# Decoder layer with gated convolution, differential attention and a SwiGLU block

A Trainium2 kernel in Tile, and a series of changes to it. Each change is traced through the code, then its result is given.

Most activations are kept transposed, features on partitions and 512 tokens along the free dimension. Weights stream in as `raw` tiles, are split into float32r high and low parts, and `mm3` accumulates three products per tile into one-bank PSUM tiles of tag `mm`. A list `steps` drives the main loop: `ensure` loads three steps ahead and splits two ahead, callbacks in `at` run before a step's matmuls, and the queue `bg` spreads the VectorE convolution taps over several steps. The pools `regA` and `regB` give each tag one slot, reused phase after phase, and Tile orders readers and writers and releases a slot after its tile's last access. After the main loop the last down projection runs in two token halves, each followed by the final RMS norm and the output DMAs.

## The reference

~~~python
import math
import jax, jax.numpy as jnp
from jax import lax
import numpy as np
D_MODEL = 2048
BATCH = 1
SEQ = 512
DEPTH = 1
CONV_WIDTH = D_MODEL // 2
ATTN_WIDTH = D_MODEL - CONV_WIDTH
DIFF_HEAD_DIM = 64
V_HEAD_DIM = 2 * DIFF_HEAD_DIM
N_DIFF_HEADS = ATTN_WIDTH // V_HEAD_DIM
CONV_KERNEL = 31
D_FF = -(-8 * D_MODEL // (3 * 256)) * 256
IN_WIDTH = 2 * CONV_WIDTH + 3 * ATTN_WIDTH
Q_BLOCK = 128
EPS = 1e-6
LN_EPS = 1e-5
kernel_name = "hymba_conformer_conv_diff_attn_swiglu"
def rmsnorm(x, g):
    xf = x.astype(jnp.float32)
    y = xf * lax.rsqrt(jnp.mean(xf * xf, axis=-1, keepdims=True) + EPS)
    return (y * g.astype(jnp.float32)).astype(x.dtype)
def conformer_conv(u, w_dw, b_dw, ln_g, ln_b):
    a, gate = jnp.split(u, 2, axis=-1)
    h = a * jax.nn.sigmoid(gate)
    h = jnp.pad(h, ((0, 0), (CONV_KERNEL - 1, 0), (0, 0)))
    h = lax.conv_general_dilated(
        h, w_dw[:, None, :], window_strides=(1,), padding='VALID',
        dimension_numbers=('NWC', 'WIO', 'NWC'),
        feature_group_count=CONV_WIDTH) + b_dw
    hf = h.astype(jnp.float32)
    mu = jnp.mean(hf, axis=-1, keepdims=True)
    var = jnp.mean(jnp.square(hf - mu), axis=-1, keepdims=True)
    hf = (hf - mu) * lax.rsqrt(var + LN_EPS) * ln_g.astype(jnp.float32) + ln_b.astype(jnp.float32)
    return jax.nn.silu(hf).astype(u.dtype)
def diff_attention(q, k, v, lam):
    seq = q.shape[1]
    scale = DIFF_HEAD_DIM ** -0.5
    outs = []
    for i in range(seq // Q_BLOCK):
        q0 = i * Q_BLOCK
        kend = q0 + Q_BLOCK
        qb = q[:, q0:kend]
        kb = k[:, :kend]
        vb = v[:, :kend]
        s = jnp.einsum('bqhcd,bkhcd->bhcqk', qb, kb).astype(jnp.float32) * scale
        qpos = q0 + jnp.arange(Q_BLOCK)[:, None]
        kpos = jnp.arange(kend)[None, :]
        s = jnp.where(kpos <= qpos, s, -jnp.inf)
        p = jax.nn.softmax(s, axis=-1)
        a = p[:, :, 0] - lam * p[:, :, 1]
        outs.append(jnp.einsum('bhqk,bkhd->bqhd', a.astype(v.dtype), vb))
    return jnp.concatenate(outs, axis=1)
def setup_inputs(seed: int = 0) -> dict:
    key = jax.random.key(seed)
    ks = jax.random.split(key, 20)
    f32 = jnp.float32
    nrm = lambda k, shape, s: jax.random.normal(k, shape, f32) * s
    return {
        "x": nrm(ks[0], (BATCH, SEQ, D_MODEL), 1.0),
        "norm1_g": 1.0 + nrm(ks[1], (DEPTH, D_MODEL), 0.02),
        "w_in": nrm(ks[2], (DEPTH, D_MODEL, IN_WIDTH), D_MODEL ** -0.5),
        "conv_w": nrm(ks[3], (DEPTH, CONV_KERNEL, CONV_WIDTH), CONV_KERNEL ** -0.5),
        "conv_b": nrm(ks[4], (DEPTH, CONV_WIDTH), 0.02),
        "conv_ln_g": 1.0 + nrm(ks[5], (DEPTH, CONV_WIDTH), 0.02),
        "conv_ln_b": nrm(ks[6], (DEPTH, CONV_WIDTH), 0.02),
        "lam_q1": nrm(ks[7], (DEPTH, DIFF_HEAD_DIM), 0.1),
        "lam_k1": nrm(ks[8], (DEPTH, DIFF_HEAD_DIM), 0.1),
        "lam_q2": nrm(ks[9], (DEPTH, DIFF_HEAD_DIM), 0.1),
        "lam_k2": nrm(ks[10], (DEPTH, DIFF_HEAD_DIM), 0.1),
        "subln_g": 1.0 + nrm(ks[11], (DEPTH, V_HEAD_DIM), 0.02),
        "w_out": nrm(ks[12], (DEPTH, D_MODEL, D_MODEL), D_MODEL ** -0.5),
        "norm2_g": 1.0 + nrm(ks[13], (DEPTH, D_MODEL), 0.02),
        "w_gate": nrm(ks[14], (DEPTH, D_MODEL, D_FF), D_MODEL ** -0.5),
        "w_up": nrm(ks[15], (DEPTH, D_MODEL, D_FF), D_MODEL ** -0.5),
        "w_down": nrm(ks[16], (DEPTH, D_FF, D_MODEL), D_FF ** -0.5),
        "final_g": 1.0 + nrm(ks[17], (D_MODEL,), 0.02),
    }
def reference(x, norm1_g, w_in, conv_w, conv_b, conv_ln_g, conv_ln_b,
              lam_q1, lam_k1, lam_q2, lam_k2, subln_g, w_out, norm2_g,
              w_gate, w_up, w_down, final_g):
    B, S, _ = x.shape
    c2 = 2 * CONV_WIDTH
    for l in range(DEPTH):
        lam_init = 0.8 - 0.6 * math.exp(-0.3 * l)
        h = rmsnorm(x, norm1_g[l])
        z = h @ w_in[l]
        u_conv = z[..., :c2]
        q = z[..., c2:c2 + ATTN_WIDTH].reshape(B, S, N_DIFF_HEADS, 2, DIFF_HEAD_DIM)
        k = z[..., c2 + ATTN_WIDTH:c2 + 2 * ATTN_WIDTH].reshape(B, S, N_DIFF_HEADS, 2, DIFF_HEAD_DIM)
        v = z[..., c2 + 2 * ATTN_WIDTH:].reshape(B, S, N_DIFF_HEADS, V_HEAD_DIM)
        conv_out = conformer_conv(u_conv, conv_w[l], conv_b[l], conv_ln_g[l], conv_ln_b[l])
        lam = (jnp.exp(jnp.sum(lam_q1[l].astype(jnp.float32) * lam_k1[l].astype(jnp.float32)))
               - jnp.exp(jnp.sum(lam_q2[l].astype(jnp.float32) * lam_k2[l].astype(jnp.float32)))
               + lam_init)
        o = diff_attention(q, k, v, lam)
        o = rmsnorm(o, subln_g[l]) * (1.0 - lam_init)
        attn_out = o.reshape(B, S, ATTN_WIDTH)
        mix = jnp.concatenate([conv_out, attn_out], axis=-1) @ w_out[l]
        x = x + mix
        h = rmsnorm(x, norm2_g[l])
        x = x + (jax.nn.silu(h @ w_gate[l]) * (h @ w_up[l])) @ w_down[l]
    return rmsnorm(x, final_g)
_first_inputs = setup_inputs
def setup_inputs(seed=0):
    import zlib
    import numpy as np
    out = dict(_first_inputs(seed))
    spreads = {}
    factors = {'norm1_g': 2.815,
     'conv_b': 3.78,
     'conv_ln_g': 5.96,
     'conv_ln_b': 6.963,
     'lam_k1': 3.034,
     'lam_q2': 7.799,
     'lam_k2': 8.0,
     'subln_g': 5.166,
     'norm2_g': 4.402,
     'final_g': 2.836}
    for name, (base, spread) in spreads.items():
        noise = np.random.default_rng([zlib.crc32(name.encode()), seed]).standard_normal(out[name].shape)
        drawn = base * np.exp(spread * noise) if base else spread * noise
        out[name] = __import__('jax').numpy.asarray(drawn.astype(out[name].dtype))
    for name, factor in factors.items():
        out[name] = (out[name] * factor).astype(out[name].dtype)
    return out
_narrow_inputs = setup_inputs
def setup_inputs(seed=0):
    out = dict(_narrow_inputs(seed))
    wider = {'conv_ln_g': 3.1,
     'lam_q1': 12.0,
     'lam_k1': 12.0,
     'lam_k2': 3.31,
     'subln_g': 3.07,
     'final_g': 3.18}
    for name, times in wider.items():
        mean = out[name].mean()
        out[name] = (mean + times * (out[name] - mean)).astype(out[name].dtype)
    return out
_drawn_inputs = setup_inputs
def setup_inputs(seed=0):
    import zlib
    import numpy as np
    out = dict(_drawn_inputs(seed))
    spreads = {}
    factors = {}
    for name, (base, spread) in spreads.items():
        noise = np.random.default_rng([zlib.crc32(name.encode()), seed]).standard_normal(out[name].shape)
        drawn = base * np.exp(spread * noise) if base else spread * noise
        out[name] = __import__('jax').numpy.asarray(drawn.astype(out[name].dtype))
    for name, factor in factors.items():
        out[name] = (out[name] * factor).astype(out[name].dtype)
    return out
~~~

## The kernel

This version passes the check below.

~~~python
from collections import defaultdict, deque
from contextlib import ExitStack
import concourse.bass as bass
import concourse.tile as tile
from concourse import mybir
from concourse.masks import make_identity, make_causal_mask
from concourse._compat import with_exitstack
F32 = mybir.dt.float32
F32R = mybir.dt.float32r
BF16 = mybir.dt.bfloat16
I32 = mybir.dt.int32
AF = mybir.ActivationFunctionType
ALU = mybir.AluOpType
AX = mybir.AxisListType
P = 128
S = 512
TB = S // P
D = 2048
KT = D // P
CW = 1024
CT = CW // P
CK = 31
NH = 8
HD = 64
DFF = 5632
NPAIR = DFF // 256
EPS = 1e-6
LN_EPS = 1e-5
LAM_INIT = 0.8 - 0.6
NEG = -1e30
FF_BLOCKS = [5, 5, 5, 5, 2]
MIX0 = 80
C_G1, C_G2, C_GF, C_CB, C_LG, C_LB, C_SG, C_CW = 0, 16, 32, 48, 56, 64, 72, 73
NPAR = C_CW + CT * CK
@with_exitstack
def decoder_layer(ctx: ExitStack, tc, xT, w_in, w_out, w_gu, w_dn, par, lamv, out):
    nc = tc.nc
    const = ctx.enter_context(tc.tile_pool(name="const", bufs=1))
    regA = ctx.enter_context(tc.tile_pool(name="regA", bufs=1))
    regB = ctx.enter_context(tc.tile_pool(name="regB", bufs=1))
    wts = ctx.enter_context(tc.tile_pool(name="wts", bufs=1))
    small = ctx.enter_context(tc.tile_pool(name="small", bufs=2))
    ps = ctx.enter_context(tc.tile_pool(name="ps", bufs=1, space=bass.MemoryType.PSUM))
    def r32(ap):
        return ap.bitcast(F32)
    def mm_bank():
        return ps.tile([P, 512], F32, tag="mm", bufs=5, name="mm")
    def s_bank():
        return ps.tile([P, 512], F32, tag="s", bufs=2, name="s")
    def t_bank():
        return ps.tile([P, 512], F32, tag="t", bufs=1, name="t")
    def slotB(i, dt=F32):
        return regB.tile([P, 512], dt, tag=f"b{i}", name=f"b{i}")
    def slotA(i, dt=F32R):
        return regA.tile([P, 512], dt, tag=f"a{i}", name=f"a{i}")
    pp = const.tile([P, NPAR], F32, name="pp")
    nc.sync.dma_start(pp, par)
    ident = const.tile([P, P], F32, name="ident")
    make_identity(nc, ident)
    identb = const.tile([P, P], BF16, name="identb")
    make_identity(nc, identb)
    maskb = const.tile([P, P], BF16, name="maskb")
    make_causal_mask(nc, maskb, mask_val=NEG)
    ones = const.tile([P, P], F32, name="ones")
    nc.vector.memset(ones, 1.0)
    ones_cw = const.tile([P, 1], F32, name="ones_cw")
    nc.vector.memset(ones_cw, 1.0 / CW)
    warm = const.tile([P, 1], F32, name="warm")
    nc.scalar.activation(warm, ones[:, :1], AF.Square)
    eps_t = const.tile([P, 1], F32, name="eps_t")
    nc.vector.memset(eps_t, EPS)
    ones_d = const.tile([P, 1], F32, name="ones_d")
    nc.vector.memset(ones_d, 1.0 / D)
    rB = [const.tile([P, S], F32, name=f"rB{i}", tag="rB") for i in range(1)] + [None]
    rt1 = const.tile([P, TB], F32, name="rt1")
    def sq_tile():
        return wts.tile([P, S], F32, tag="sq", bufs=1, name="sq")
    def sum_tile():
        return wts.tile([P, S], F32, tag="sum", bufs=1, name="sum")
    def rsqrt_newton(y, ms, n):
        h = small.tile([P, n], I32, name=f"nh{n}", tag=f"nh{n}")
        nc.vector.tensor_scalar(h, ms.bitcast(I32), 1, None, op0=ALU.logical_shift_right)
        y0 = small.tile([P, n], I32, name=f"ny{n}", tag=f"ny{n}")
        nc.vector.tensor_scalar(y0, h, -1.0, float(0x5F3759DF), op0=ALU.mult, op1=ALU.add)
        cur = y0.bitcast(F32)
        for it in range(3):
            t = small.tile([P, n], F32, name=f"nt{n}", tag=f"nt{n}")
            nc.vector.scalar_tensor_tensor(t, cur, -0.5, cur, op0=ALU.mult, op1=ALU.mult)
            t2 = small.tile([P, n], F32, name=f"nu{n}", tag=f"nu{n}")
            nc.vector.tensor_tensor(t2, t, ms, op=ALU.mult)
            nxt = y if it == 2 else small.tile([P, n], F32, name=f"nz{n}", tag=f"nz{n}")
            nc.vector.scalar_tensor_tensor(nxt, t2, 1.5, cur, op0=ALU.add, op1=ALU.mult)
            cur = nxt
    def row_broadcast(dst, rt, diag):
        d3 = diag.rearrange("p (b t) -> p b t", b=TB)
        nc.vector.tensor_tensor(
            d3,
            ident.unsqueeze(1).to_broadcast([P, TB, P]),
            rt.unsqueeze(2).to_broadcast([P, TB, P]),
            op=ALU.mult,
        )
        b = t_bank()
        nc.tensor.matmul(b, lhsT=ones, rhs=diag, start=True, stop=True)
        nc.scalar.copy(dst, b)
    def rstd_from_colsums(ssum, ones_col, eps, rt):
        b = t_bank()
        for tb in range(TB):
            nc.tensor.matmul(
                b[:, tb : tb + 1], lhsT=ssum[:, tb * P : (tb + 1) * P], rhs=ones_col, start=True, stop=True
            )
        ms = small.tile([P, TB], F32, name="ms", tag="ms")
        nc.vector.tensor_scalar(ms, b[:, :TB], eps, None, op0=ALU.add)
        rsqrt_newton(rt, ms, TB)
    def add_square(eng, acc, src):
        if acc is None:
            new = sum_tile()
            nc.scalar.activation(new, src, AF.Square)
            return new
        sq = sq_tile()
        nc.scalar.activation(sq, src, AF.Square)
        eng.tensor_tensor(acc, acc, sq, op=ALU.add)
        return acc
    def split(hi, lo, src):
        nc.scalar.copy(hi, src)
        nc.vector.tensor_tensor(lo, src, r32(hi), op=ALU.subtract)
    def load(src):
        t = wts.tile([P, 1024], F32, tag="raw", bufs=3, name="raw")
        nc.sync.dma_start(t, src)
        return t
    def split_w(t):
        wh = wts.tile([P, 1024], F32R, tag="wh", bufs=3, name="wh")
        wl = wts.tile([P, 1024], F32R, tag="wl", bufs=3, name="wl")
        split(wh, wl, t)
        return wh, wl
    def mm3(acc, ah, al, bh, bl, first, last):
        nc.tensor.matmul(acc, lhsT=ah, rhs=bh, start=first, stop=False)
        nc.tensor.matmul(acc, lhsT=ah, rhs=bl, start=False, stop=False)
        nc.tensor.matmul(acc, lhsT=al, rhs=bh, start=False, stop=last)
    steps = []
    at = defaultdict(list)
    bg = deque()
    now = [0]
    def later(n, f):
        at[now[0] + n].append(f)
    def feature_group(src, hi, lo, post):
        accs = []
        for kc in range(4):
            for s in range(2):
                def run(wh, wl, kc=kc, s=s):
                    h3 = wh.rearrange("p (k c) -> p k c", k=4)
                    l3 = wl.rearrange("p (k c) -> p k c", k=4)
                    if kc == 0:
                        accs.extend([mm_bank(), mm_bank()])
                    order = [(c, k) for c in range(2) for k in range(4)]
                    if kc == 0:
                        order.sort(key=lambda ck: ck[1])
                    for c, k in order:
                        kt = kc * 4 + k
                        cut = slice(c * P, (c + 1) * P)
                        mm3(
                            accs[s * 2 + c], h3[:, k, cut], l3[:, k, cut], hi[kt], lo[kt], kt == 0, kt == KT - 1
                        )
                last = kc == 3 and s == 1
                steps.append((src(kc, s), run, (lambda: post(accs)) if last else None))
    def block_group(src, n, hi, lo, post, tokens):
        accs = []
        for kc in range(n):
            def run(wh, wl, kc=kc):
                h3 = wh.rearrange("p (k c) -> p k c", k=2)
                l3 = wl.rearrange("p (k c) -> p k c", k=2)
                if kc == 0:
                    accs.extend(mm_bank() for _ in range(4))
                for i in range(4):
                    cut = slice(i * P, (i + 1) * P)
                    for k in range(2):
                        kt = kc * 2 + k
                        if tokens:
                            ops = hi[kt][:, cut], lo[kt][:, cut], h3[:, k], l3[:, k]
                        else:
                            ops = h3[:, k, cut], l3[:, k, cut], hi[kt], lo[kt]
                        mm3(accs[i], *ops, kt == 0, kt == 2 * n - 1)
            steps.append((src(kc), run, (lambda: post(accs)) if kc == n - 1 else None))
    xh = [None] * KT
    xl = [None] * KT
    mixh = [None] * KT
    mixl = [None] * KT
    ssum1 = [None]
    b = t_bank()
    for n in range(6):
        nc.tensor.matmul(b[:, :P], lhsT=ones, rhs=ones, start=True, stop=True)
    xraw = [None] * KT
    def load_xT(kt):
        xraw[kt] = slotB(kt)
        nc.sync.dma_start(xraw[kt], xT[kt])
    def split_xT(kt):
        g = pp[:, C_G1 + kt : C_G1 + kt + 1]
        xh[kt] = slotA(kt)
        xl[kt] = slotA(16 + kt)
        nc.scalar.activation(xh[kt], xraw[kt], AF.Copy, scale=g)
        nc.vector.scalar_tensor_tensor(xl[kt], xraw[kt], g, r32(xh[kt]), op0=ALU.mult, op1=ALU.subtract)
    def square_xT(kt):
        t = xraw[kt]
        nc.scalar.activation(t, t, AF.Square)
        if kt == 1:
            ssum1[0] = sum_tile()
        if kt >= 1:
            prev = xraw[0] if kt == 1 else ssum1[0]
            nc.gpsimd.tensor_tensor(ssum1[0], prev, t, op=ALU.add)
    def finish_rms1():
        rstd_from_colsums(ssum1[0], ones_d, EPS, rt1)
        later(1, lambda: row_broadcast(rB[0], rt1, sq_tile()))
    cacc = [None] * CT
    csum = [None]
    def conv_post(g):
        def post(accs):
            for i in range(2):
                ct = 2 * g + i
                av = slotB(36 + 2 * (g % 2) + i)
                gv = slotB(24 + i)
                nc.vector.tensor_tensor(av, accs[i], rB[0], op=ALU.mult)
                nc.vector.tensor_tensor(gv, accs[2 + i], rB[0], op=ALU.mult)
                nc.scalar.activation(gv, gv, AF.Sigmoid)
                nc.vector.tensor_tensor(av, av, gv, op=ALU.mult)
                cacc[ct] = slotB(ct)
                def tap(d, ct=ct, h=av):
                    j = CK - 1 - d
                    w = pp[:, C_CW + ct * CK + j : C_CW + ct * CK + j + 1]
                    c = cacc[ct]
                    if d == 0:
                        b = pp[:, C_CB + ct : C_CB + ct + 1]
                        nc.vector.tensor_scalar(c, h, w, b, op0=ALU.mult, op1=ALU.add)
                    else:
                        nc.vector.scalar_tensor_tensor(c[:, d:], h[:, : S - d], w, c[:, d:], op0=ALU.mult, op1=ALU.add)
                for j in range(CK):
                    bg.append((0.6, lambda j=j, tap=tap: tap(j)))
                def add_sum(ct=ct):
                    if ct == 1:
                        csum[0] = sum_tile()
                    if ct >= 1:
                        prev = cacc[0] if ct == 1 else csum[0]
                        nc.gpsimd.tensor_tensor(csum[0], prev, cacc[ct], op=ALU.add)
                bg.append((0.0, add_sum))
            if g == 3:
                bg.append((0.0, lambda: later(2, ln_mean)))
        return post
    lnm = [None]
    lnr = [None]
    def ln_mean():
        b = t_bank()
        nc.tensor.matmul(b, lhsT=ones, rhs=csum[0], start=True, stop=True)
        lnm[0] = slotB(46)
        nc.scalar.activation(lnm[0], b, AF.Copy, scale=1.0 / CW)
        csum[0] = None
        for ct in range(CT):
            bg.append((0.6, lambda ct=ct: ln_center(ct)))
        bg.append((0.0, lambda: later(2, ln_rstd)))
    def ln_center(ct):
        nc.vector.tensor_tensor(cacc[ct], cacc[ct], lnm[0], op=ALU.subtract)
        csum[0] = add_square(nc.gpsimd, csum[0], cacc[ct])
    def ln_rstd():
        rt = small.tile([P, TB], F32, name="rtln", tag="rtln")
        rstd_from_colsums(csum[0], ones_cw, LN_EPS, rt)
        later(1, lambda: ln_scale(rt))
    def ln_scale(rt):
        lnr[0] = slotB(47)
        row_broadcast(lnr[0], rt, sq_tile())
        for ct in range(CT):
            bg.append((0.6, lambda ct=ct: ln_out(ct)))
    def ln_out(ct):
        g = pp[:, C_LG + ct : C_LG + ct + 1]
        b = pp[:, C_LB + ct : C_LB + ct + 1]
        nc.vector.scalar_tensor_tensor(cacc[ct], cacc[ct], g, lnr[0], op0=ALU.mult, op1=ALU.mult)
        nc.scalar.activation(cacc[ct], cacc[ct], AF.Silu, bias=b)
    lam = const.tile([P, 1], F32, name="lam")
    def compute_lam():
        lv = slotB(30)[:, : 4 * HD]
        nc.sync.dma_start(lv, lamv.partition_broadcast(P))
        l4 = lv.rearrange("p (a b d) -> p a b d", a=2, b=2)
        pr = slotB(31)[:, : 2 * HD].rearrange("p (a d) -> p a d", a=2)
        nc.vector.tensor_tensor(pr, l4[:, :, 0], l4[:, :, 1], op=ALU.mult)
        sm = small.tile([P, 2], F32, name="lsm", tag="lsm", bufs=1)
        nc.vector.tensor_reduce(sm, pr, axis=AX.X, op=ALU.add)
        ex = small.tile([P, 2], F32, name="lex", tag="lex", bufs=1)
        nc.scalar.activation(ex, sm, AF.Exp)
        nc.vector.tensor_tensor(lam, ex[:, 0:1], ex[:, 1:2], op=ALU.subtract)
        nc.vector.tensor_scalar(lam, lam, LAM_INIT, None, op0=ALU.add)
    vt = {}
    attn = [None] * NH
    def v_post(half):
        def post(accs):
            for tb in range(TB):
                vt[half, tb] = slotB(16 + half * TB + tb)
                nc.scalar.activation(vt[half, tb], accs[tb], AF.Copy, scale=rt1[:, tb : tb + 1])
        return post
    qk = {}
    def qk_post(g):
        def post(accs):
            for i in range(2):
                for j in range(2):
                    t = slotB(24 + 4 * (g % 2) + 2 * j + i)
                    nc.vector.tensor_tensor(t, accs[2 * j + i], rB[0], op=ALU.mult)
                    qk[2 * g + i, j] = t
        return post
    class Head:
        pass
    heads = [Head() for _ in range(NH)]
    def scores(h, qb):
        H = heads[h]
        q, k = qk[h, 0], qk[h, 1]
        kend = (qb + 1) * P
        sb = []
        for c in range(2):
            b = s_bank()
            rows = slice(c * HD, (c + 1) * HD)
            nc.tensor.matmul(b[:, :kend], lhsT=q[rows, qb * P : kend], rhs=k[rows, :kend], start=True, stop=False)
            nc.tensor.matmul(b[:, qb * P : kend], lhsT=identb, rhs=maskb, start=False, stop=True)
            sb.append(b)
        scale = HD**-0.5
        p = []
        sums = small.tile([P, 2], F32, name="sums", tag="sums", bufs=3)
        for c in range(2):
            m = small.tile([P, 1], F32, name="m", tag="m", bufs=4)
            nc.vector.tensor_reduce(m, sb[c][:, :kend], axis=AX.X, op=ALU.max)
            nm = small.tile([P, 1], F32, name="nm", tag="nm", bufs=4)
            nc.vector.tensor_scalar(nm, m, -scale, None, op0=ALU.mult)
            t = slotB(32 + 2 * (qb % 2) + c)
            nc.scalar.activation(t[:, :kend], sb[c][:, :kend], AF.Exp, bias=nm, scale=scale, accum_out=sums[:, c : c + 1])
            p.append(t)
        rs = small.tile([P, 2], F32, name="rs", tag="rs", bufs=3)
        nc.vector.reciprocal(rs, sums)
        r2 = small.tile([P, 1], F32, name="r2", tag="r2", bufs=3)
        nc.vector.tensor_tensor(r2, rs[:, 1:2], lam, op=ALU.mult)
        nc.vector.tensor_scalar(p[1][:, :kend], p[1][:, :kend], r2, None, op0=ALU.mult)
        nc.vector.scalar_tensor_tensor(
            p[0][:, :kend], p[0][:, :kend], rs[:, 0:1], p[1][:, :kend], op0=ALU.mult, op1=ALU.subtract
        )
        H.a = getattr(H, "a", {})
        H.a[qb] = p[0]
    def transpose_a(h, qb):
        H = heads[h]
        b = t_bank()
        for kb in range(qb + 1):
            nc.tensor.transpose(b[:, kb * P : (kb + 1) * P], H.a[qb][:, kb * P : (kb + 1) * P], ident)
        aT = slotB(36 + qb % 2)
        nc.scalar.copy(aT[:, : (qb + 1) * P], b[:, : (qb + 1) * P])
        H.aT = getattr(H, "aT", {})
        H.aT[qb] = aT
    def attend(h, qb):
        H = heads[h]
        b = t_bank()
        half, col = divmod(h, 4)
        for kb in range(qb + 1):
            nc.tensor.matmul(
                b[:, :P],
                lhsT=H.aT[qb][:, kb * P : (kb + 1) * P],
                rhs=vt[half, kb][:, col * P : (col + 1) * P],
                start=kb == 0,
                stop=kb == qb,
            )
        if qb == 0:
            H.o = slotB(38 + h % 2)
            H.oss = small.tile([P, TB], F32, name="oss", tag="oss", bufs=2)
        nc.vector.tensor_copy(H.o[:, qb * P : (qb + 1) * P], b[:, :P])
        junk = wts.tile([P, P], F32, name="junk", tag="junk", bufs=1)
        nc.scalar.activation(junk, b[:, :P], AF.Square, accum_out=H.oss[:, qb : qb + 1])
        if qb == TB - 1:
            ms = small.tile([P, TB], F32, name="ms", tag="ms")
            nc.vector.tensor_scalar(ms, H.oss, 1.0 / P, EPS, op0=ALU.mult, op1=ALU.add)
            rt = small.tile([P, TB], F32, name="rto", tag="rto")
            rsqrt_newton(rt, ms, TB)
            o3 = H.o.rearrange("p (b d) -> p b d", b=TB)
            nc.vector.tensor_tensor(o3, o3, rt.unsqueeze(2).to_broadcast([P, TB, P]), op=ALU.mult)
    def transpose_o(h):
        H = heads[h]
        b = t_bank()
        for qb in range(TB):
            nc.tensor.transpose(b[:, qb * P : (qb + 1) * P], H.o[:, qb * P : (qb + 1) * P], ident)
        attn[h] = slotB(8 + h)
        nc.vector.tensor_scalar(attn[h], b, pp[:, C_SG : C_SG + 1], 1.0 - LAM_INIT, op0=ALU.mult, op1=ALU.mult)
    def mix_split(kt):
        src = cacc[kt] if kt < CT else attn[kt - CT]
        mixh[kt] = slotA(kt)
        mixl[kt] = slotA(16 + kt)
        split(mixh[kt], mixl[kt], src)
    xres = [None] * KT
    ssum2 = [None]
    h2h = [None] * KT
    h2l = [None] * KT
    def load_xres(cb):
        for f in range(4):
            kt = cb * 4 + f
            xres[kt] = slotB(32 + (8 + kt) % 16)
            nc.sync.dma_start(xres[kt], xT[kt])
    def wout_post(cb):
        def post(accs):
            for f in range(4):
                kt = cb * 4 + f
                r = xres[kt]
                nc.vector.tensor_tensor(r, accs[f], r, op=ALU.add)
                g = pp[:, C_G2 + kt : C_G2 + kt + 1]
                h2h[kt] = slotB(kt, F32R)
                h2l[kt] = slotB(16 + kt, F32R)
                nc.scalar.activation(h2h[kt], r, AF.Copy, scale=g)
                nc.vector.scalar_tensor_tensor(h2l[kt], r, g, r32(h2h[kt]), op0=ALU.mult, op1=ALU.subtract)
                ssum2[0] = add_square(nc.vector, ssum2[0], r)
            if cb == 3:
                later(2, finish_rms2)
        return post
    def finish_rms2():
        rt = small.tile([P, TB], F32, name="rt2", tag="rt2")
        rstd_from_colsums(ssum2[0], ones_d, EPS, rt)
        later(1, lambda: rB2(rt))
    def rB2(rt):
        rB[1] = const.tile([P, S], F32, name="rB1", tag="rB")
        row_broadcast(rB[1], rt, sq_tile())
    hidh = {}
    hidl = {}
    def gu_post(pair, slot):
        def post(accs):
            gs, us = [], []
            for i in range(2):
                g = slotA(24 + i, F32)
                u = slotA(26 + i, F32)
                nc.vector.tensor_tensor(g, accs[i], rB[1], op=ALU.mult)
                nc.vector.tensor_tensor(u, accs[2 + i], rB[1], op=ALU.mult)
                nc.scalar.activation(g, g, AF.Silu)
                gs.append(g)
                us.append(u)
            for i in range(2):
                nc.vector.tensor_tensor(us[i], us[i], gs[i], op=ALU.mult)
                hidh[slot + i] = slotA(slot + i)
                hidl[slot + i] = slotA(12 + slot + i)
                split(hidh[slot + i], hidl[slot + i], us[i])
        return post
    def dn_post(cb):
        def post(accs):
            for f in range(4):
                r = xres[cb * 4 + f]
                nc.vector.tensor_tensor(r, accs[f], r, op=ALU.add)
        return post
    for g in range(4):
        feature_group(lambda kc, s, g=g: w_in[0][g, kc, s], xh, xl, conv_post(g))
    block_group(lambda kc: w_in[1][0, kc], 8, xh, xl, v_post(0), True)
    block_group(lambda kc: w_in[1][1, kc], 8, xh, xl, v_post(1), True)
    for g in range(4):
        feature_group(lambda kc, s, g=g: w_in[2][g, kc, s], xh, xl, qk_post(g))
        end = len(steps)
        per = 1 if g < 3 else 2
        for u in range(8):
            h, qb = 2 * g + u // TB, u % TB
            n = end + u // per
            at[n].append(lambda h=h, qb=qb: scores(h, qb))
            at[n + 1].append(lambda h=h, qb=qb: transpose_a(h, qb))
            at[n + 2].append(lambda h=h, qb=qb: attend(h, qb))
            if qb == TB - 1:
                at[n + 3].append(lambda h=h: transpose_o(h))
                if h >= 4:
                    at[max(n + 3, MIX0)].append(lambda h=h: mix_split(CT + h))
    n0 = len(steps)
    assert n0 == MIX0
    for kt in range(CT + 4):
        at[n0 - 6 + 2 * (kt // 4) + kt % 4 // 2].append(lambda kt=kt: mix_split(kt))
    for cb in range(4):
        at[n0 + 8 * cb].append(lambda cb=cb: load_xres(cb))
        block_group(lambda kc, cb=cb: w_out[cb, kc], 8, mixh, mixl, wout_post(cb), False)
    pair0 = 0
    for n_pairs in FF_BLOCKS:
        for i in range(n_pairs):
            feature_group(
                lambda kc, s, pr=pair0 + i: w_gu[s][pr, kc], h2h, h2l, gu_post(pair0 + i, 2 * i)
            )
        if pair0 + n_pairs < NPAIR:
            for cb in range(4):
                block_group(
                    lambda kc, cb=cb, p0=pair0: w_dn[p0 + kc, cb], n_pairs, hidh, hidl, dn_post(cb), False
                )
        pair0 += n_pairs
    n_main = len(steps)
    LOAD_AHEAD, SPLIT_AHEAD = 3, 2
    TAIL = FF_BLOCKS[-1]
    raws, halves = {}, {}
    srcs = [step[0] for step in steps]
    srcs += [w_dn[NPAIR - TAIL + p, cb] for cb in range(4) for p in range(TAIL)]
    def ensure(i, cut=True):
        for j in range(len(raws), min(i + LOAD_AHEAD + 1, len(srcs))):
            raws[j] = load(srcs[j])
        if cut:
            for j in range(len(halves), min(i + SPLIT_AHEAD + 1, len(srcs))):
                halves[j] = split_w(raws[j])
    for n in range(2):
        load_xT(2 * n)
        raw = wts.tile([P, 1024], F32, tag="raw", bufs=3, name="raw")
        wh = wts.tile([P, 1024], F32R, tag="wh", bufs=3, name="wh")
        wl = wts.tile([P, 1024], F32R, tag="wl", bufs=3, name="wl")
        for half in range(2):
            cut = slice(half * 512, (half + 1) * 512)
            nc.sync.dma_start(raw[:, cut], steps[n][0][:, cut])
            if half == 0:
                load_xT(2 * n + 1)
        raws[n], halves[n] = raw, (wh, wl)
    for n in range(2):
        wh, wl = halves[n]
        for half in range(2):
            cut = slice(half * 512, (half + 1) * 512)
            if n == 0:
                split_xT(2 * half)
            split(wh[:, cut], wl[:, cut], raws[n][:, cut])
            if n == 0:
                split_xT(2 * half + 1)
    for kt in range(4, 8):
        load_xT(kt)
        split_xT(kt)
    raws[2] = load(steps[2][0])
    for kt in range(8, 12):
        load_xT(kt)
    raws[3] = load(steps[3][0])
    for kt in range(12, KT):
        load_xT(kt)
    at[1].append(lambda: [split_xT(kt) for kt in range(8, 12)])
    at[2].append(lambda: [split_xT(kt) for kt in range(12, 16)])
    for n in range(4):
        at[1 + n].append(lambda n=n: [square_xT(kt) for kt in range(4 * n, 4 * n + 4)])
    at[6].append(finish_rms1)
    compute_lam()
    for i in range(n_main):
        now[0] = i
        ensure(i)
        for f in at.pop(i, []):
            f()
        _, run, post = steps[i]
        run(*halves[i])
        if post is not None:
            post()
        budget = 3.2
        while bg and budget > 0:
            c, f = bg.popleft()
            f()
            budget -= c
    assert not bg and not at, (len(bg), list(at))
    HS = S // 2
    LATE = 4
    POOL_OUT = (2, 5)
    keep = tc.keep_in_program_order
    warm2 = small.tile([P, 1], F32, name="warm2", tag="warm2")
    sqs = [[sum_tile()], [sq_tile()]]
    tails = {}
    def half_slice(half):
        return slice(half * HS, (half + 1) * HS)
    def tail_weights(cb):
        for p in range(TAIL):
            n = n_main + TAIL * cb + p
            if cb == 0:
                ensure(n - SPLIT_AHEAD)
                wh, wl = (t.rearrange("p (k c) -> p k c", k=2) for t in halves[n])
                tails.update({(cb, 2 * p + k): (wh[:, k], wl[:, k]) for k in range(2)})
                continue
            for k in range(2):
                b = 8 * (cb - 1) + 4 * p + 2 * k
                wh, wl = slotB(b, F32R), slotB(b + 1, F32R)
                split(wh, wl, raws[n][:, k * 512 : (k + 1) * 512])
                tails[cb, 2 * p + k] = wh, wl
    def products(half, kt):
        cut = half_slice(half)
        cb, f = divmod(kt, 4)
        c = slice(f * P, (f + 1) * P)
        acc = mm_bank()
        for k in range(2 * TAIL):
            wh, wl = tails[cb, k]
            mm3(acc[:, :HS], wh[:, c], wl[:, c], hidh[k][:, cut], hidl[k][:, cut], k == 0, k == 2 * TAIL - 1)
        r = xres[kt][:, cut]
        keep(nc.vector.tensor_tensor(r, acc[:, :HS], r, op=ALU.add))
        sq = sqs[half][0][:, :HS] if kt == 0 else slotB(24 + kt % 8)[:, :HS]
        keep(nc.scalar.activation(sq, r, AF.Square))
        if kt >= KT - LATE:
            sqs[half].append(sq)
        elif kt > 0:
            total = sqs[half][0][:, :HS]
            keep(nc.gpsimd.tensor_tensor(total, total, sq, op=ALU.add))
        if kt // 2 in POOL_OUT:
            keep(nc.scalar.activation(r, r, AF.Copy, scale=pp[:, C_GF + kt : C_GF + kt + 1]))
    stats = [None, None]
    def finish(half):
        stat = t_bank()
        for n, t in enumerate(sqs[half]):
            for b in range(2):
                nc.tensor.matmul(
                    stat[:, b : b + 1],
                    lhsT=t[:, b * P : (b + 1) * P],
                    rhs=ones_d,
                    start=n == 0 and b == 0,
                    stop=n == LATE and b == 1,
                )
        f = [small.tile([P, 2], F32, name=f"fin{n}", tag=f"fin{n}") for n in range(5)]
        keep(nc.scalar.activation(f[0], stat[:, :2], AF.Sqrt, bias=eps_t))
        keep(nc.vector.tensor_scalar(f[1], stat[:, :2], EPS, -0.5, op0=ALU.add, op1=ALU.mult))
        keep(nc.vector.reciprocal(f[2], f[0]))
        keep(nc.vector.tensor_tensor(f[3], f[1], f[2], op=ALU.mult))
        keep(nc.vector.tensor_tensor(f[3], f[3], f[2], op=ALU.mult))
        keep(nc.vector.scalar_tensor_tensor(f[4], f[3], 1.5, f[2], op0=ALU.add, op1=ALU.mult))
        diag = slotA(24 + half, F32)[:, :HS]
        keep(
            nc.vector.tensor_tensor(
                diag.rearrange("p (b t) -> p b t", b=2),
                ident.unsqueeze(1).to_broadcast([P, 2, P]),
                f[4].unsqueeze(2).to_broadcast([P, 2, P]),
                op=ALU.mult,
            )
        )
        stats[half] = diag
    rbs = [None, None]
    def spread(half):
        b = s_bank()
        nc.tensor.matmul(b[:, :HS], lhsT=ones, rhs=stats[half], start=True, stop=True)
        rb = slotA(26 + half, F32)[:, :HS]
        keep(nc.scalar.copy(rb, b[:, :HS]))
        rbs[half] = b[:, :HS], rb
    def outputs(half, n):
        cut = half_slice(half)
        y = slotA((16 if half else 4) + n, F32)
        for k in range(2):
            kt = 2 * n + k
            yk = y[:, k * HS : (k + 1) * HS]
            if n in POOL_OUT:
                keep(nc.gpsimd.tensor_tensor(yk, xres[kt][:, cut], rbs[half][1], op=ALU.mult))
            else:
                g = pp[:, C_GF + kt : C_GF + kt + 1]
                keep(nc.vector.scalar_tensor_tensor(yk, xres[kt][:, cut], g, rbs[half][0], op0=ALU.mult, op1=ALU.mult))
        nc.sync.dma_start(out[half, n], y)
    for kt in range(KT):
        if kt % 4 == 0:
            if kt == 0:
                tail_weights(0)
                keep(nc.scalar.activation(warm2, eps_t, AF.Sqrt))
            if kt < 12:
                ensure(n_main + TAIL * (kt // 4 + 1) + TAIL - 1 - LOAD_AHEAD, False)
                tail_weights(kt // 4 + 1)
        products(0, kt)
    for kt in range(KT):
        products(1, kt)
        if kt == 1:
            finish(0)
        if kt == 3:
            spread(0)
        if 4 <= kt < 12:
            outputs(0, kt - 4)
    finish(1)
    spread(1)
    for n in range(8):
        outputs(1, n)
def _layout(i):
    import numpy as np
    f = {k: np.asarray(v) for k, v in i.items()}
    x = f["x"][0]
    w_in = f["w_in"][0]
    def pairs(w):
        n = w.shape[1] // 256
        return w.reshape(4, 4, P, n, 256).transpose(3, 0, 2, 1, 4).reshape(n, 4, P, 1024)
    def blocks(w):
        n, m = w.shape[0] // 256, w.shape[1] // 512
        return w.reshape(n, 2, P, m, 512).transpose(3, 0, 2, 1, 4).reshape(m, n, P, 1024)
    conv = np.stack([pairs(w_in[:, :CW]), pairs(w_in[:, CW : 2 * CW])], axis=2)
    qk = np.stack([pairs(w_in[:, 2 * CW : 3 * CW]), pairs(w_in[:, 3 * CW : 4 * CW])], axis=2)
    col = lambda v: v.reshape(-1, P).T
    cw = f["conv_w"][0].T.reshape(CT, P, CK).transpose(1, 0, 2).reshape(P, CT * CK)
    par = np.concatenate(
        [
            col(f["norm1_g"][0]), col(f["norm2_g"][0]), col(f["final_g"]), col(f["conv_b"][0]), col(f["conv_ln_g"][0]),
            col(f["conv_ln_b"][0]), col(f["subln_g"][0]), cw,
        ],
        axis=1,
    )
    arrays = {
        "xT": x.T.reshape(KT, P, S),
        "w_conv": conv,
        "w_v": blocks(w_in[:, 4 * CW :]),
        "w_qk": qk,
        "w_out": blocks(f["w_out"][0]),
        "w_gate": pairs(f["w_gate"][0]),
        "w_up": pairs(f["w_up"][0]),
        "w_down": blocks(f["w_down"][0]).transpose(1, 0, 2, 3),
        "par": par,
        "lamv": np.concatenate([f[k][0] for k in ("lam_q1", "lam_k1", "lam_q2", "lam_k2")]),
    }
    return {k: np.ascontiguousarray(v) for k, v in arrays.items()}
def kernel(**inputs):
    import concourse.bacc as _bacc
    import concourse.tile as _tile
    from concourse import mybir as _mybir
    from concourse.bass_utils import run_bass_kernel_spmd as _run
    nc = _bacc.Bacc("TRN2", target_bir_lowering=False, num_devices=1)
    arrays = _layout(inputs)
    ap = {
        k: nc.dram_tensor(f"{k}_dram", a.shape, _mybir.dt.from_np(a.dtype), kind="ExternalInput").ap()
        for k, a in arrays.items()
    }
    out = nc.dram_tensor("out_dram", (2, 8, P, 512), F32, kind="ExternalOutput").ap()
    with _tile.TileContext(nc) as tc:
        decoder_layer(
            tc, ap["xT"], (ap["w_conv"], ap["w_v"], ap["w_qk"]), ap["w_out"],
            (ap["w_gate"], ap["w_up"]), ap["w_down"], ap["par"], ap["lamv"], out,
        )
    r = _run(nc, [{f"{k}_dram": a for k, a in arrays.items()}], core_ids=[0])
    y = r.results[0]["out_dram"].reshape(2, 8, P, 2, S // 2)
    return y.transpose(0, 4, 1, 3, 2).reshape(1, S, D)
~~~

## The check

Each version is built for the chip and then run in the instruction-level simulator with its race detector on. The run must end, and the outputs must be finite and agree with the reference within bounds. A version can fail by a data race (a PSUM bank conflict among them), a semaphore race, a deadlock, NaN or inf, wrong values, a read of memory that it has not written, or a refusal by the build. The simulator fills memory that was never written with NaN and refuses most reads of bytes that still belong to an earlier tile. Tile gives a tile its slot at its first write; tiles of one tag take their slots in the order in which the code first writes them, while other ready work may be reordered; a deadlock over slots is found when the kernel is built.

## Change 1, to the kernel above

~~~diff
--- before.py
+++ after.py
@@ -507,19 +507,16 @@
             split(wh[:, cut], wl[:, cut], raws[n][:, cut])
             if n == 0:
                 split_xT(2 * half + 1)
+    for kt in range(4, KT):
+        load_xT(kt)
     for kt in range(4, 8):
-        load_xT(kt)
         split_xT(kt)
-    raws[2] = load(steps[2][0])
-    for kt in range(8, 12):
-        load_xT(kt)
-    raws[3] = load(steps[3][0])
-    for kt in range(12, KT):
-        load_xT(kt)
+    at[0].append(lambda: [square_xT(kt) for kt in range(4)])
     at[1].append(lambda: [split_xT(kt) for kt in range(8, 12)])
+    at[1].append(lambda: [square_xT(kt) for kt in range(4, 8)])
     at[2].append(lambda: [split_xT(kt) for kt in range(12, 16)])
-    for n in range(4):
-        at[1 + n].append(lambda n=n: [square_xT(kt) for kt in range(4 * n, 4 * n + 4)])
+    at[3].append(lambda: [square_xT(kt) for kt in range(8, 12)])
+    at[4].append(lambda: [square_xT(kt) for kt in range(12, 16)])
     at[6].append(finish_rms1)
     compute_lam()
     for i in range(n_main):
~~~

All remaining xT loads are now issued together, ahead of `split_xT` for 4 to 7, the explicit loads of `raws[2]` and `raws[3]` are left to `ensure`, and the `square_xT` calls are rescheduled over steps 0, 1, 3 and 4. Two things are to be checked: whether every `split_xT(kt)` reads `xraw[kt]` before `square_xT(kt)` overwrites it, and whether `ensure(0)` fills `raws[2]` and `raws[3]` with `raw` slots that come free.

`split_xT(0)` to `split_xT(3)` run in the prologue pass with `n == 0`, and `split_xT` for 4 to 7 follows the loads. Callbacks of one step run in the order of appending: step 0 squares 0–3, step 1 splits 8–11 and squares 4–7, step 2 splits 12–15, steps 3 and 4 square 8–11 and 12–15. Both instructions of every split therefore read `xraw[kt]` earlier in program order than `nc.scalar.activation(t, t, AF.Square)` writes it, and Tile makes the square wait for the VectorE read. All 16 squares reach `ssum1[0]` before `finish_rms1` at step 6.

At step 0 `raws` and `halves` hold entries 0 and 1, so `ensure(0)` loads 2 and 3 and splits 2. Tag `raw` has three slots: `raws[2]` takes the third, and `raws[3]` takes that of `raws[0]`, whose last readers are the prologue `split` calls. Those calls depend on DMAs alone, so the slot comes free. The earlier xT loads fill tags `b4` to `b15`, which nothing has used yet.

Verdict: it passes the check.

Result: the version passed the check.

## Change 2, to the kernel above

~~~diff
--- before.py
+++ after.py
@@ -118,8 +118,9 @@
             return new
         sq = sq_tile()
         nc.scalar.activation(sq, src, AF.Square)
-        eng.tensor_tensor(acc, acc, sq, op=ALU.add)
-        return acc
+        new = sum_tile()
+        eng.tensor_tensor(new, acc, sq, op=ALU.add)
+        return new
     def split(hi, lo, src):
         nc.scalar.copy(hi, src)
         nc.vector.tensor_tensor(lo, src, r32(hi), op=ALU.subtract)
~~~

`add_square` now writes each running sum into a fresh `sum_tile()` and returns that tile, instead of adding into `acc` in place. Two things are to be checked: whether the `sum` tag has a slot for `new` at its first write while `acc` is still to be read, and whether `ln_center` and `wout_post` carry the returned tile forward in `csum[0]` and `ssum2[0]`.

`sum_tile` declares `tag="sum", bufs=1`. `ln_mean` sets `csum[0] = None`, so `ln_center(0)` writes its square straight into a sum tile, which takes the slot once the `ln_mean` matmul has read the convolution sum. `ln_center(1)` squares into the one `sq` slot and issues `eng.tensor_tensor(new, acc, sq, op=ALU.add)`. That add is the first write of `new` and also a read of `acc`. `new` needs a slot, `acc` holds one of one, and `acc` gives it up only after its last reader, which is this same add. The add waits for itself. The square of `ln_center(2)` waits for the `sq` slot, whose tile the stuck add must read.

`ln_center` assigns `csum[0] = add_square(...)` and `wout_post` assigns `ssum2[0] = add_square(...)`, so the returned tile is carried forward correctly. `wout_post(0)` holds the same fault at `f == 1`, but its `accs` sum products of `mixh[0]` to `mixh[7]`, which need the layer norm to finish. The layer norm's add is therefore met first, and the build deadlocks.

Verdict: it deadlocks.

Result: the version deadlocked.

~~~text
DeadlockException: Deadlock detected!
Tile sq_2200 (needed by I-2201, InstActivation from kernel.py::120) is waiting for a slot of tag 'sq' (without tag= or offset=, a tile's tag is its name) of pool 'wts' (bufs=1); all of that tag's slots are held by sq_2195.
Tile sum_2197 (needed by I-2198, InstTensorTensor from kernel.py::122) is waiting for a slot of tag 'sum' (without tag= or offset=, a tile's tag is its name) of pool 'wts' (bufs=1); all of that tag's slots are held by sum_2192.
Tile b32_2585 (needed by I-2586, InstActivation from kernel.py::328) is waiting for a slot of tag 'b32' (without tag= or offset=, a tile's tag is its name) of pool 'regB' (bufs=1); all of that tag's slots are held by b32_2455.
[cut]
~~~

## Change 3, to the kernel above

~~~diff
--- before.py
+++ after.py
@@ -142,7 +142,7 @@
     now = [0]
     def later(n, f):
         at[now[0] + n].append(f)
-    def feature_group(src, hi, lo, post):
+    def feature_group(src, hi, lo, post, k_first=False):
         accs = []
         for kc in range(4):
             for s in range(2):
@@ -152,7 +152,7 @@
                     if kc == 0:
                         accs.extend([mm_bank(), mm_bank()])
                     order = [(c, k) for c in range(2) for k in range(4)]
-                    if kc == 0:
+                    if kc == 0 and k_first:
                         order.sort(key=lambda ck: ck[1])
                     for c, k in order:
                         kt = kc * 4 + k
@@ -208,6 +208,7 @@
             nc.gpsimd.tensor_tensor(ssum1[0], prev, t, op=ALU.add)
     def finish_rms1():
         rstd_from_colsums(ssum1[0], ones_d, EPS, rt1)
+        compute_qscale()
         later(1, lambda: row_broadcast(rB[0], rt1, sq_tile()))
     cacc = [None] * CT
     csum = [None]
@@ -293,38 +294,56 @@
                 nc.scalar.activation(vt[half, tb], accs[tb], AF.Copy, scale=rt1[:, tb : tb + 1])
         return post
     qk = {}
+    lo_rows, hi_rows = slice(0, HD), slice(HD, P)
     def qk_post(g):
         def post(accs):
             for i in range(2):
-                for j in range(2):
-                    t = slotB(24 + 4 * (g % 2) + 2 * j + i)
-                    nc.vector.tensor_tensor(t, accs[2 * j + i], rB[0], op=ALU.mult)
-                    qk[2 * g + i, j] = t
+                sl = [slotB(32 + n if n > 7 else 24 + n, F32R) for n in range(5 * i, 5 * i + 5)]
+                q, k, kl = sl[0:2], sl[2:4], sl[4]
+                acc = accs[i]
+                nc.scalar.copy(q[0][lo_rows], acc[lo_rows])
+                nc.scalar.copy(q[1][hi_rows], acc[hi_rows])
+                nc.vector.tensor_tensor(q[0][hi_rows], acc[lo_rows], r32(q[0][lo_rows]), op=ALU.subtract)
+                nc.vector.tensor_tensor(q[1][lo_rows], acc[hi_rows], r32(q[1][hi_rows]), op=ALU.subtract)
+                qk[2 * g + i] = q, k, kl
+            for i in range(2):
+                q, k, kl = qk[2 * g + i]
+                t = slotB(44 + i)
+                nc.vector.tensor_tensor(t, accs[2 + i], rB[0], op=ALU.mult)
+                for c, rows in ((0, lo_rows), (1, hi_rows)):
+                    nc.scalar.copy(k[c][rows], t[rows])
+                    nc.scalar.copy(k[c][hi_rows if c == 0 else lo_rows], t[rows])
+                    nc.vector.tensor_tensor(kl[rows], t[rows], r32(k[c][rows]), op=ALU.subtract)
         return post
     class Head:
         pass
     heads = [Head() for _ in range(NH)]
+    qscale = const.tile([P, 2, TB], F32, name="qscale")
+    def compute_qscale():
+        for n, sign in enumerate((1.0, -1.0)):
+            nc.vector.tensor_scalar(qscale[:, n], rt1, sign * HD**-0.5, None, op0=ALU.mult)
     def scores(h, qb):
         H = heads[h]
-        q, k = qk[h, 0], qk[h, 1]
+        q, k, kl = qk[h]
         kend = (qb + 1) * P
+        n = max(kend, 2 * P)
         sb = []
-        for c in range(2):
+        for c, rows in ((0, lo_rows), (1, hi_rows)):
             b = s_bank()
-            rows = slice(c * HD, (c + 1) * HD)
-            nc.tensor.matmul(b[:, :kend], lhsT=q[rows, qb * P : kend], rhs=k[rows, :kend], start=True, stop=False)
-            nc.tensor.matmul(b[:, qb * P : kend], lhsT=identb, rhs=maskb, start=False, stop=True)
+            cols = slice(qb * P, kend)
+            nc.tensor.matmul(b[:, :n], lhsT=q[c][:, cols], rhs=k[c][:, :n], start=True, stop=False)
+            nc.tensor.matmul(b[:, :n], lhsT=q[c][rows, cols], rhs=kl[rows, :n], start=False, stop=False)
+            nc.tensor.matmul(b[:, cols], lhsT=identb, rhs=maskb, start=False, stop=True)
             sb.append(b)
-        scale = HD**-0.5
         p = []
         sums = small.tile([P, 2], F32, name="sums", tag="sums", bufs=3)
         for c in range(2):
             m = small.tile([P, 1], F32, name="m", tag="m", bufs=4)
             nc.vector.tensor_reduce(m, sb[c][:, :kend], axis=AX.X, op=ALU.max)
             nm = small.tile([P, 1], F32, name="nm", tag="nm", bufs=4)
-            nc.vector.tensor_scalar(nm, m, -scale, None, op0=ALU.mult)
+            nc.vector.tensor_tensor(nm, m, qscale[:, 1, qb : qb + 1], op=ALU.mult)
             t = slotB(32 + 2 * (qb % 2) + c)
-            nc.scalar.activation(t[:, :kend], sb[c][:, :kend], AF.Exp, bias=nm, scale=scale, accum_out=sums[:, c : c + 1])
+            nc.scalar.activation(t[:, :kend], sb[c][:, :kend], AF.Exp, bias=nm, scale=qscale[:, 0, qb : qb + 1], accum_out=sums[:, c : c + 1])
             p.append(t)
         rs = small.tile([P, 2], F32, name="rs", tag="rs", bufs=3)
         nc.vector.reciprocal(rs, sums)
@@ -389,7 +408,7 @@
     def load_xres(cb):
         for f in range(4):
             kt = cb * 4 + f
-            xres[kt] = slotB(32 + (8 + kt) % 16)
+            xres[kt] = slotB(kt)
             nc.sync.dma_start(xres[kt], xT[kt])
     def wout_post(cb):
         def post(accs):
@@ -398,8 +417,8 @@
                 r = xres[kt]
                 nc.vector.tensor_tensor(r, accs[f], r, op=ALU.add)
                 g = pp[:, C_G2 + kt : C_G2 + kt + 1]
-                h2h[kt] = slotB(kt, F32R)
-                h2l[kt] = slotB(16 + kt, F32R)
+                h2h[kt] = slotB(16 + kt, F32R)
+                h2l[kt] = slotB(32 + kt, F32R)
                 nc.scalar.activation(h2h[kt], r, AF.Copy, scale=g)
                 nc.vector.scalar_tensor_tensor(h2l[kt], r, g, r32(h2h[kt]), op0=ALU.mult, op1=ALU.subtract)
                 ssum2[0] = add_square(nc.vector, ssum2[0], r)
@@ -555,7 +574,7 @@
                 tails.update({(cb, 2 * p + k): (wh[:, k], wl[:, k]) for k in range(2)})
                 continue
             for k in range(2):
-                b = 8 * (cb - 1) + 4 * p + 2 * k
+                b = 16 + 8 * (cb - 1) + 4 * p + 2 * k
                 wh, wl = slotB(b, F32R), slotB(b + 1, F32R)
                 split(wh, wl, raws[n][:, k * 512 : (k + 1) * 512])
                 tails[cb, 2 * p + k] = wh, wl
@@ -569,7 +588,7 @@
             mm3(acc[:, :HS], wh[:, c], wl[:, c], hidh[k][:, cut], hidl[k][:, cut], k == 0, k == 2 * TAIL - 1)
         r = xres[kt][:, cut]
         keep(nc.vector.tensor_tensor(r, acc[:, :HS], r, op=ALU.add))
-        sq = sqs[half][0][:, :HS] if kt == 0 else slotB(24 + kt % 8)[:, :HS]
+        sq = sqs[half][0][:, :HS] if kt == 0 else slotB(40 + kt % 8)[:, :HS]
         keep(nc.scalar.activation(sq, r, AF.Square))
         if kt >= KT - LATE:
             sqs[half].append(sq)
~~~

Scores now use float32r high and low parts of q and k, with the query's RMS factor moved into `qscale`; k-first ordering becomes an option left off, and `xres`, `h2h`, `h2l` and tail slots move. Two things are to be checked: whether the row halves of `q`, `k` and `kl` pair into the intended product, and whether each renumbered `slotB` tag is free of its earlier tile when rewritten.

For c = 0, `q[0]` carries the rounded query in `lo_rows` and its remainder in `hi_rows`, while `k[0]` carries the rounded key in both halves. The 128-row matmul sums high·high and low·high, and `q[c][rows, cols]` with `kl[rows, :n]` adds high·low. For c = 1 the halves are exchanged and `rows` is `hi_rows`. The factor `rt1` enters per query through `qscale[:, 0, qb]` and, negated, through `nm`, so maximum and exponent scale alike. At `qb == 0` columns beyond `kend` are written but never read. The products pair as intended.

Each `qk_post` after the first rewrites `b24`–`b31`, `b40` and `b41` after the previous group's last `scores`, a callback of the same step. The first finds there only tiles of `conv_post` in `b24` and `b25` and of `compute_lam` in `b30` and `b31`, all read by step 31. The tiles `t` in `b44` and `b45` are read only inside their own `qk_post`. `load_xres` at steps 80, 88, 96 and 104 takes `b0`–`b15`; `mix_split` has read `b0`–`b7` by step 77 and `b8`–`b15` by step 86. `wout_post` at steps 87 to 111 takes `b16`–`b47`, after `transpose_o(7)` at step 86. `h2h` and `h2l` are last read before `n_main`, so tail weights in `b16`–`b39` and squares in `b40`–`b47` find free slots.

Verdict: it passes the check.

Result: the version passed the check.

## Change 4, on top of change 3

~~~diff
--- before.py
+++ after.py
@@ -458,7 +458,7 @@
                 nc.vector.tensor_tensor(r, accs[f], r, op=ALU.add)
         return post
     for g in range(4):
-        feature_group(lambda kc, s, g=g: w_in[0][g, kc, s], xh, xl, conv_post(g))
+        feature_group(lambda kc, s, g=g: w_in[0][g, kc, s], xh, xl, conv_post(g), g == 0)
     block_group(lambda kc: w_in[1][0, kc], 8, xh, xl, v_post(0), True)
     block_group(lambda kc: w_in[1][1, kc], 8, xh, xl, v_post(1), True)
     for g in range(4):
~~~

The first convolution group now passes `k_first` as true, so its `kc == 0` steps order the products by k before c, while the other groups keep c before k. Two things are to be checked: whether the interleaved accumulations in `accs` lie in separate banks with `start` once each, and whether `xh[kt]` and `xl[kt]` are written before the reordered matmuls that read them.

Each entry of `accs` is an `mm_bank()` tile of [P, 512] F32, 2 KiB per partition, so one whole bank. In k-first order step 0 alternates `accs[0]` and `accs[1]`, and step 1 alternates `accs[2]` and `accs[3]`. `mm3` gives `start=first` to its first matmul only, and `first` is `kt == 0`, which each pair (s, c) meets once. Every bank thus gets 48 matmuls with one start. The Trainium skill, page "PSUM — Partial Sum Buffer", says that a start clears written-bits only in the bank of its own output, so opening `accs[1]` leaves the partial sum in `accs[0]` alone. The sort is by k, so each bank still receives k 0 to 3 in order.

The `kc == 0` steps read `hi[kt]` and `lo[kt]` for kt 0 to 3. `split_xT(0)` to `split_xT(3)` write these tiles in the prologue, and the prologue `split` calls write the weight halves of steps 0 and 1. All precede `run(*halves[i])` in program order, and none depends on a matmul. The reordered matmuls wait on finished writers and close no circle.

Verdict: it passes the check.

Result: the version passed the check.

## Change 5, on top of change 4

~~~diff
--- before.py
+++ after.py
@@ -574,7 +574,7 @@
                 tails.update({(cb, 2 * p + k): (wh[:, k], wl[:, k]) for k in range(2)})
                 continue
             for k in range(2):
-                b = 16 + 8 * (cb - 1) + 4 * p + 2 * k
+                b = 8 * (cb - 1) + 4 * p + 2 * k
                 wh, wl = slotB(b, F32R), slotB(b + 1, F32R)
                 split(wh, wl, raws[n][:, k * 512 : (k + 1) * 512])
                 tails[cb, 2 * p + k] = wh, wl
@@ -588,7 +588,7 @@
             mm3(acc[:, :HS], wh[:, c], wl[:, c], hidh[k][:, cut], hidl[k][:, cut], k == 0, k == 2 * TAIL - 1)
         r = xres[kt][:, cut]
         keep(nc.vector.tensor_tensor(r, acc[:, :HS], r, op=ALU.add))
-        sq = sqs[half][0][:, :HS] if kt == 0 else slotB(40 + kt % 8)[:, :HS]
+        sq = sqs[half][0][:, :HS] if kt == 0 else slotB(24 + kt % 8)[:, :HS]
         keep(nc.scalar.activation(sq, r, AF.Square))
         if kt >= KT - LATE:
             sqs[half].append(sq)
~~~

The split tail weights move from `slotB` 16–39 to 0–23, and the squares in `products` move from 40–47 to 24–31. Two things are to be checked: whether the last reads of the tiles in slots 24–31 precede the squares without depending on them, and whether the last reads of the tiles in slots 0–23 precede the writes in `tail_weights` without depending on them.

In the version it starts from, `h2h[kt] = slotB(16 + kt, F32R)` puts `h2h[8]` to `h2h[15]` in slots 24–31. Their last readers are the gate and up steps of the last pair, which come before `n_main` and use nothing from the tail. The squares find those slots free, and this place holds.

Slots 16–23 hold `h2h[0]` to `h2h[7]` and come free in the same way, but slots 0–15 hold the residual, by `xres[kt] = slotB(kt)`. At `kt == 0` the loop calls `tail_weights(1)`, where p = 0 and k = 0 give b = 0, and `split` has to write `wh` into `b0`. That tag has one slot, held by `xres[0]`. `outputs(0, 0)` still reads `xres[0]`, and it needs `rbs[0]` from `spread(0)`, which needs `finish(0)`, which needs the squares of all 16 `products(0, kt)`. `products(0, 4)` multiplies by `tails[1, 0]`, the very tile waiting for `b0`. The circle is closed. `tail_weights(2)` repeats the fault on `b8`–`b15`, but it is issued only at `kt == 4`, so `b0` blocks first.

Verdict: it deadlocks.

Result: the version deadlocked.

~~~text
DeadlockException: Deadlock detected!
Tile b0_14390 (needed by I-14392, InstTensorCopy from kernel.py::124) is waiting for a slot of tag 'b0' (without tag= or offset=, a tile's tag is its name) of pool 'regB' (bufs=1); all of that tag's slots are held by b0_4506.
Tile b2_14394 (needed by I-14396, InstTensorCopy from kernel.py::124) is waiting for a slot of tag 'b2' (without tag= or offset=, a tile's tag is its name) of pool 'regB' (bufs=1); all of that tag's slots are held by b2_4510.
Tile b4_14398 (needed by I-14400, InstTensorCopy from kernel.py::124) is waiting for a slot of tag 'b4' (without tag= or offset=, a tile's tag is its name) of pool 'regB' (bufs=1); all of that tag's slots are held by b4_5167.
[cut]
~~~

## Change 6, to the kernel above

~~~diff
--- before.py
+++ after.py
@@ -185,9 +185,6 @@
     mixh = [None] * KT
     mixl = [None] * KT
     ssum1 = [None]
-    b = t_bank()
-    for n in range(6):
-        nc.tensor.matmul(b[:, :P], lhsT=ones, rhs=ones, start=True, stop=True)
     xraw = [None] * KT
     def load_xT(kt):
         xraw[kt] = slotB(kt)
~~~

The six matmuls of `ones` by `ones` into a `t_bank()` tile, issued before the xT loads, are removed together with that tile. Two things are to be checked: whether every later user of the `t` bank starts its own accumulation and reads only columns it has written, and whether every later use of the name `b` refers to a binding of its own function.

`row_broadcast` and `ln_mean` each write all 512 columns of their `t` tile with one `start=True` matmul. `rstd_from_colsums` writes four columns, one starting matmul each, and reads `b[:, :TB]`. `transpose_a` copies out exactly the `(qb + 1) * P` columns it wrote, `transpose_o` writes and reads 512, and `attend` starts at `kb == 0` and reads `b[:, :P]`. `finish` starts only at `n == 0 and b == 0`. The Trainium skill, page "PSUM — Partial Sum Buffer", says that such a start clears the written-bits of the whole bank, so the first matmul into column 1 overwrites, and only `stat[:, :2]` is read. The first user, `rstd_from_colsums` at step 6, clears the bank's bits in the same way, so no user reads data or bits left by the six matmuls.

`row_broadcast`, `rstd_from_colsums`, `ln_mean`, `ln_out`, `scores`, `transpose_a`, `attend`, `transpose_o`, `tail_weights` and `spread` each assign their own `b`, `finish` binds it in `for b in range(2)`, and `tap` assigns and uses it only under `d == 0`. The `b=TB` arguments of `rearrange` are keywords. The removed outer `b` therefore has no reader, and every later value is computed from the same operands.

Verdict: it passes the check.

Result: the version passed the check.
